# A change to a kernel

A Trainium2 kernel in Tile for eight cores. Each change is traced through the code before it is run; then its result is given, and at the end why.

## The inputs

From the reference program:

~~~python
D_MODEL = 1024
BATCH = 1
SEQ = 256
DEPTH = 1
HEAD_DIM = 64
N_HEADS_DSA = (D_MODEL // 2) // HEAD_DIM
N_HEADS_MOBA = (D_MODEL // 2) // HEAD_DIM
W_DSA = N_HEADS_DSA * HEAD_DIM
W_MOBA = N_HEADS_MOBA * HEAD_DIM
N_IDX_HEADS = 4
IDX_DIM = 64
DSA_TOPK = 256
MOBA_BLOCK = 256
MOBA_TOPK = 3
D_FF = ((8 * D_MODEL // 3 + 255) // 256) * 256
D_PLE = 256
ROPE_THETA = 10000.0
EPS = 1e-6
DSA_Q_BLOCK = 128
MOBA_Q_BLOCK = 16
IN_SPLITS = (W_DSA, HEAD_DIM, HEAD_DIM, N_IDX_HEADS * IDX_DIM, IDX_DIM, N_IDX_HEADS,
             W_MOBA, W_MOBA, W_MOBA)
N_IN = sum(IN_SPLITS)
kernel_name = "hymba_dsa_moba_hybrid_layer"
_drawn_inputs = setup_float32
def setup_float32(seed: int = 0) -> dict:
    key = jax.random.key(0)
    ks = jax.random.split(key, 16)
    f32 = jnp.float32
    nrm = lambda k, shape, fan_in: jax.random.normal(k, shape, f32) * (fan_in ** -0.5)
    gain = lambda k, n: 1.0 + 0.02 * jax.random.normal(k, (DEPTH, n), f32)
    return {
        "x": jax.random.normal(ks[0], (BATCH, SEQ, D_MODEL), f32),
        "p": jax.random.normal(ks[1], (DEPTH, BATCH, SEQ, D_PLE), f32),
        "g_attn": gain(ks[2], D_MODEL),
        "w_in": nrm(ks[3], (DEPTH, D_MODEL, N_IN), D_MODEL),
        "g_idx_k": gain(ks[4], IDX_DIM),
        "w_out": nrm(ks[5], (DEPTH, W_DSA + W_MOBA, D_MODEL), W_DSA + W_MOBA),
        "g_ffn": gain(ks[6], D_MODEL),
        "w_gate": nrm(ks[7], (DEPTH, D_MODEL, D_FF), D_MODEL),
        "w_up": nrm(ks[8], (DEPTH, D_MODEL, D_FF), D_MODEL),
        "w_down": nrm(ks[9], (DEPTH, D_FF, D_MODEL), D_FF),
        "g_ple": gain(ks[10], D_MODEL),
        "w_ple_gate": nrm(ks[11], (DEPTH, D_MODEL, D_MODEL), D_MODEL),
        "w_ple_proj": nrm(ks[12], (DEPTH, D_PLE, D_MODEL), D_PLE),
        "g_final": 1.0 + 0.02 * jax.random.normal(ks[13], (D_MODEL,), f32),
    }
def setup_float32(seed=0):
    import zlib
    import numpy as np
    out = dict(_drawn_inputs(seed))
    spreads = {}
    factors = {'g_attn': 2.886, 'g_idx_k': 4.099, 'g_ffn': 4.084, 'g_ple': 8.0, 'g_final': 2.734}
    for name, (base, spread) in spreads.items():
        noise = np.random.default_rng([zlib.crc32(name.encode()), seed]).standard_normal(out[name].shape)
        drawn = base * np.exp(spread * noise) if base else spread * noise
        out[name] = __import__('jax').numpy.asarray(drawn.astype(out[name].dtype))
    for name, factor in factors.items():
        out[name] = (out[name] * factor).astype(out[name].dtype)
    return out
def setup_inputs():
    return {k: jnp.asarray(v).astype(jnp.bfloat16) for k, v in setup_float32(0).items()}
~~~

## The kernel

This version passes the check below. Parts that the changes do not touch are left out, as marked.

~~~python
import ml_dtypes
import numpy as np
import concourse.bass as bass
from concourse import mybir
BF = mybir.dt.bfloat16
F32 = mybir.dt.float32
ACTF = mybir.ActivationFunctionType
ALU = mybir.AluOpType
AX = mybir.AxisListType
W8 = ("core_a", "core_b", "hbm")
GROUPS = [list(range(8))]
EPS = 1e-6
NEG = -1.0e30
MARK = -3.0e38
def input_shard_spec():
    return {
        "w_gate": (None, None, W8),
        "w_up": (None, None, W8),
        "w_down": (None, W8, None),
        "p": (None, None, W8, None),
    }
def dchunk(c):
    return 2 * (c % 4) + c // 4
def _tables():
    half = 32
    inv = 10000.0 ** (-np.arange(half, dtype=np.float64) / half)
    ang = np.arange(256, dtype=np.float64)[:, None] * inv[None, :]
# ... lines 28 to 42 stand in the diff
    with tc.manual_schedule(engines={ET.PE, ET.DVE, ET.Activation, ET.Pool, ET.SP}):
        _body(tc, ins, outs)
# ... lines 45 to 53 stand in the diff
    with tc.sbuf_pool(name="sb", bufs=1) as sb, tc.psum_pool(name="ps", bufs=7) as pp, \
            tc.psum_pool(name="pw", bufs=1) as pw:
        def st(shape, dt, name):
            return sb.tile(shape, dt, name=name)
        def bank(shape, dt, name):
            return pp.tile(shape, dt, name=name, tag="bank")
        dma, adma = nc.sync.dma_start, nc.scalar.dma_start
        wr = ins["w_in"][0].rearrange("(k p) n -> p k n", p=128)
# ... lines 62 to 92 stand in the diff
        wd = st([128, 3, 1024], BF, "wd")
        wpp = st([128, 2, 1024], BF, "wpp")
        wpg = st([128, 8, 1024], BF, "wpg")
        e4 = st([4, 128], BF, "e4")
        gfin = st([4, 256], BF, "gfin")
        pown = st([32, 256], BF, "pown")
        wov = ins["w_out"][0].rearrange("(a h d) n -> a d h n", a=2, d=64)
        wgv = ins["w_gate"][0].rearrange("(k p) n -> p k n", p=128)
        wuv = ins["w_up"][0].rearrange("(k p) n -> p k n", p=128)
        wpv = ins["w_ple_gate"][0].rearrange("(k p) n -> p k n", p=128)
        hist = []
        def bulk(out, in_, after=None):
            i = dma(out=out, in_=in_)
            if len(hist) >= 2:
                tc.add_manual_dep(i.ins, hist[-2].ins.name, SYNC, reason="bulk load throttle")
            if after is not None:
                tc.add_manual_dep(i.ins, after.ins.name, SYNC, reason="bulk load start")
            hist.append(i)
        for hf in range(2):
            for a in (1, 0):
                bulk(wo[64 * (1 - a):64 * (1 - a) + 64, 4 * hf:4 * hf + 4], wov[a, :, 4 * hf:4 * hf + 4])
        for hf in range(2):
            bulk(wg[:, 4 * hf:4 * hf + 4], wgv[:, 4 * hf:4 * hf + 4])
            bulk(wu[:, 4 * hf:4 * hf + 4], wuv[:, 4 * hf:4 * hf + 4])
        bulk(wd[:, 0:2], ins["w_down"][0, 0:256, :].rearrange("(c p) n -> p c n", p=128))
        bulk(wd[0:96, 2], ins["w_down"][0, 256:352, :])
        dma(out=e4[:], in_=d_e4[:, :])
        dma(out=gfin[:], in_=ins["g_final"].rearrange("(q n) -> q n", q=4))
        dma(out=pown[:], in_=ins["p"][0, 0])
        bulk(wpp[:], ins["w_ple_proj"][0].rearrange("(k p) n -> p k n", p=128))
        wz = st([128, 512], BF, "wz")
        V.memset(wz[:], 0.0)
        ident = st([128, 128], BF, "ident")
        P.memset(ident[:], 0.0)
        P.affine_select(out=ident[:], in_=ident[:], pattern=[[-1, 128]], compare_op=ALU.not_equal,
                        fill=1.0, base=0, channel_multiplier=1)
        idf = st([128, 128], F32, "idf")
# ... lines 130 to 144 stand in the diff
                T.matmul(wps[:, 0:w], wz[:, 0:128], wz[:, 0:w], start=True, stop=True)
        warm(7)
        gps = bank([128, 8], BF, "gps")
        T.transpose(gps[:], gT24[0:8], ident[0:8, 0:8])
        gT = st([128, 24], F32, "gT")
        V.tensor_copy(out=gT[:, 0:8], in_=gps[:])
# ... lines 151 to 158 stand in the diff
            for hf in range(2):
                tp = bank([128, 4, 128], BF, "tp")
                tps[i, hf] = tp
                for k in range(4):
                    kx = 4 * hf + k
                    T.transpose(tp[:, k], x[:, i, 128 * kx:128 * kx + 128], ident[:])
        def evac_x(i, hf, eng):
            o = xR[:, 4 * hf:4 * hf + 4, 128 * i:128 * i + 128]
            if eng is V:
                V.tensor_copy(out=o, in_=tps[i, hf][:])
            else:
# ... lines 170 to 192 stand in the diff
            P.tensor_tensor(out=gtab[:, i, 64:96], in0=rtab[:, i, 64:96], in1=gik[:, 32:64], op=ALU.mult)
# ... lines 194 to 223 stand in the diff
                    for h in range(4):
# ... lines 225 to 336 stand in the diff
            V.max(out=m8[:], in_=cur[0][:])
            nxt = st([128, 256], F32, f"work{rd}")
# ... lines 339 to 407 stand in the diff
            for s in range(2):
                T.transpose(dtp[:, s], ds[e].pn[:, 128 * s:128 * s + 128], ident[:])
            dT = st([128, 2, 128], BF, f"dT{e}")
            if e == 0:
                S.activation(out=dT[:], in_=dtp[:], func=ACTF.Copy)
# ... lines 413 to 423 stand in the diff
                T.matmul(hps[32 * q:32 * q + 32, :], yT[:, h], wo[:, h, 256 * q:256 * q + 256],
                         start=(h == 0), stop=(h == 7), tile_position=(0, 32 * q))
        warm(2)
        V.tensor_copy(out=gT[:, 8:24], in_=gps2[:, 8:24])
        hn = st([128, 256], F32, "hn")
        V.tensor_tensor(out=hn[:], in0=hps[:], in1=xq[:], op=ALU.add)
        def row_rstd(src, name, scale=1.0):
            jk = st([128, 256], F32, name + "jk")
            mq = st([128, 1], F32, name + "mq")
            S.activation(out=jk[:], in_=src, func=ACTF.Square, scale=1.0 / 32.0, accum_out=mq[:])
            gp = bank([128, 1], F32, name + "gp")
            T.matmul(gp[:], grp[:], mq[:], start=True, stop=True)
            me = st([128, 1], F32, name + "me")
            V.tensor_scalar(out=me[:], in0=gp[:], scalar1=EPS, scalar2=None, op0=ALU.add)
            rs = st([128, 1], F32, name + "rs")
            P.tensor_tensor(out=rs[:], in0=me[:], in1=mhalf[:, 0:1], op=ALU.pow)
            return rs
        r1 = row_rstd(hn[:], "h1")
        fn = st([128, 256], BF, "fn")
        V.tensor_scalar(out=fn[:], in0=hn[:], scalar1=r1[:], scalar2=None, op0=ALU.mult)
        warm(4)
        ftp = bank([128, 2, 128], BF, "ftp")
        for hf in range(2):
            T.transpose(ftp[:, hf], fn[:, 128 * hf:128 * hf + 128], ident[:])
        fT = st([128, 8, 32], BF, "fT")
        V.tensor_tensor(out=fT[:].rearrange("p (h q) t -> p h q t", h=2),
                        in0=ftp[:].rearrange("p h (q t) -> p h q t", q=4), in1=gain(8), op=ALU.mult)
        fA = st([128, 8, 256], BF, "fA")
        with tc.collective(replica_groups=GROUPS, shared_outs=[fA[:]], sems=1) as cc:
            inc = cc.remote_dma_broadcast_einops(fA[:], fT[:].rearrange("p c t -> p (c t)"),
                                                 remote_sem=cc.sems[0], repeat="R p f -> S p R f")
            cc.wait_inc(cc.sems[0], inc, acquire=[fA[:]])
        hb = st([128, 256], BF, "hb")
        V.tensor_copy(out=hb[:], in_=hn[:])
        ptp2 = bank([128, 2, 32], BF, "ptp2")
        for k in range(2):
            T.transpose(ptp2[:, k], pown[:, 128 * k:128 * k + 128], ident[0:32, 0:32])
        pTo = st([128, 2, 32], BF, "pTo")
        V.tensor_copy(out=pTo[:], in_=ptp2[:])
        gfp = bank([128, 256], F32, "gfp")
        T.matmul(gfp[:], e4[:], gfin[:], start=True, stop=True)
        gfb = st([128, 256], F32, "gfb")
        S.activation(out=gfb[:], in_=gfp[:], func=ACTF.Copy)
        ppp = bank([128, 256], F32, "ppp")
        for k in range(2):
            for q in range(4):
                T.matmul(ppp[32 * q:32 * q + 32, :], pTo[:, k], wpp[:, k, 256 * q:256 * q + 256],
                         start=(k == 0), stop=(k == 1), tile_position=(0, 32 * q))
        pps = st([128, 256], F32, "pps")
        S.activation(out=pps[:], in_=ppp[:], func=ACTF.Copy, scale=0.5)
        warm(8)
        fv = fA[:].rearrange("p R (c t) -> p c R t", c=8)
        act = st([128, 3, 256], BF, "act")
        MT = [(0, 128), (128, 128), (256, 96)]
        for mi, (m0, mn) in enumerate(MT):
            pg = bank([128, 256], F32, "pg")
            pu = bank([128, 256], F32, "pu")
            for k in range(8):
                mmi = T.matmul(pg[0:mn], wg[:, dchunk(k), m0:m0 + mn], fv[:, k], start=(k == 0), stop=(k == 7))
                if mi == 0 and k == 0:
                    for kk in range(4):
                        bulk(wpg[:, 2 * kk:2 * kk + 2], wpv[:, 2 * kk:2 * kk + 2], after=mmi)
            for k in range(8):
                T.matmul(pu[0:mn], wu[:, dchunk(k), m0:m0 + mn], fv[:, k], start=(k == 0), stop=(k == 7))
            th = st([128, 256], F32, f"th{mi}")
            S.activation(out=th[0:mn], in_=pg[0:mn], func=ACTF.Tanh, scale=0.5)
            sg = st([128, 256], F32, f"sg{mi}")
            V.scalar_tensor_tensor(out=sg[0:mn], in0=th[0:mn], scalar=1.0, in1=pg[0:mn], op0=ALU.add, op1=ALU.mult)
            V.scalar_tensor_tensor(out=act[0:mn, mi], in0=sg[0:mn], scalar=0.5, in1=pu[0:mn], op0=ALU.mult, op1=ALU.mult)
        sd = st([128, 8, 8, 32], BF, "sd")
        pds = [bank([128, 2, 256], F32, "pd") for _ in range(4)]
        for b in range(4):
            for j in range(2):
                d = dchunk(2 * b + j)
                for mi, (m0, mn) in enumerate(MT):
                    T.matmul(pds[b][:, j], wd[0:mn, mi, 128 * d:128 * d + 128], act[0:mn, mi], start=(mi == 0), stop=(mi == 2))
            o = sd[:].rearrange("p S c t -> p c S t")[:, 2 * b:2 * b + 2]
            i_ = pds[b][:].rearrange("p c (S t) -> p c S t", S=8)
            if b % 2 == 0:
                S.activation(out=o, in_=i_, func=ACTF.Copy)
# ... lines 504 to 506 left out
        with tc.collective(replica_groups=GROUPS, shared_outs=[rv[:]], sems=1) as cc:
            inc = cc.remote_dma_broadcast_einops(rv[:], sd[:].rearrange("p S c t -> p S (c t)"),
                                                 remote_sem=cc.sems[0], rearrange="R p S f -> S p R f")
            cc.wait_inc(cc.sems[0], inc, acquire=[rv[:]])
        dps = bank([128, 2, 128], F32, "dps")
        for hf in range(2):
            T.matmul(dps[:, hf], hb[:, 128 * hf:128 * hf + 128], ident[:], start=(hf == 0), stop=False)
        warm(10)
        for R in range(8):
            T.matmul(dps[:].rearrange("p a b -> p (a b)"), ident[:], rv[:, R], start=False, stop=(R == 7))
        sq = st([128, 8, 32], BF, "sq")
        S.activation(out=sq[:], in_=dps[:], func=ACTF.Square, scale=1.0 / 32.0)
        hgT = st([128, 8, 32], BF, "hgT")
        V.tensor_tensor(out=hgT[:].rearrange("p (h q) t -> p h q t", h=2),
                        in0=dps[:].rearrange("p h (q t) -> p h q t", q=4), in1=gain(16), op=ALU.mult)
        h2T = st([128, 256], BF, "h2T")
        S.activation(out=h2T[:], in_=dps[:], func=ACTF.Copy)
        msp = bank([128, 1], F32, "msp")
        zps = bank([128, 256], F32, "zps")
        for c in range(8):
            for q in range(4):
                T.matmul(msp[32 * q:32 * q + 32, :], sq[:, c], ones[:], start=(c == 0), stop=(c == 7),
                         tile_position=(0, 32 * q))
        for c in range(8):
            for q in range(4):
                T.matmul(zps[32 * q:32 * q + 32, :], hgT[:, c], wpg[:, dchunk(c), 256 * q:256 * q + 256],
                         start=(c == 0), stop=(c == 7), tile_position=(0, 32 * q))
        nps = bank([128, 256], F32, "nps")
        for hf in range(2):
            for q in range(4):
                c = hf * 4 + q
                T.matmul(nps[32 * q:32 * q + 32, 128 * hf:128 * hf + 128], h2T[:, 32 * c:32 * c + 32], ident[:],
                         start=True, stop=True, tile_position=(0, 32 * q))
        m2 = st([128, 1], F32, "m2")
        V.tensor_scalar(out=m2[:], in0=msp[:], scalar1=EPS, scalar2=4.0, op0=ALU.add, op1=ALU.mult)
        r2h = st([128, 1], F32, "r2h")
        P.tensor_tensor(out=r2h[:], in0=m2[:], in1=mhalf[:, 0:1], op=ALU.pow)
        tg = st([128, 256], F32, "tg")
        S.activation(out=tg[:], in_=zps[:], func=ACTF.Tanh, scale=r2h[:])
        warm(6)
        dl_ = st([128, 256], F32, "dl_")
        V.scalar_tensor_tensor(out=dl_[:], in0=tg[:], scalar=1.0, in1=pps[:], op0=ALU.add, op1=ALU.mult)
        h3 = st([128, 256], F32, "h3")
        V.tensor_tensor(out=h3[:], in0=nps[:], in1=dl_[:], op=ALU.add)
        r3 = row_rstd(h3[:], "h3")
        og = st([128, 256], BF, "og")
        V.scalar_tensor_tensor(out=og[:], in0=h3[:], scalar=r3[:], in1=gfb[:], op0=ALU.mult, op1=ALU.mult)
        oA = st([128, 8, 256], BF, "oA")
        with tc.collective(replica_groups=GROUPS, shared_outs=[oA[:]], sems=1) as cc:
            inc = cc.remote_dma_broadcast_einops(oA[:], og[:], remote_sem=cc.sems[0], repeat="R p f -> S p R f")
            cc.wait_inc(cc.sems[0], inc, acquire=[oA[:]])
        of = outs[0][0].rearrange("(R t) (q n) -> q t R n", t=32, q=4)
        for q in range(4):
            dma(out=of[q], in_=oA[32 * q:32 * q + 32])
~~~

## The check

Each version is built for the chip and then run in the instruction-level simulator with its race detector on. The run must end, and the outputs must be finite and agree with the reference within bounds. A version can fail by a data race, a semaphore race, a deadlock, NaN or inf, wrong values, a read of memory that it has not written, or a refusal by the build. The simulator fills memory that was never written with NaN and refuses most reads of bytes that still belong to an earlier tile. Tile gives a tile its slot at its first write; tiles of one tag take their slots in the order in which the code first writes them, while other ready work may be reordered; a deadlock over slots is found when the kernel is built.

## Change 1, to the kernel above

~~~diff
--- before.py
+++ after.py
@@ -28,15 +28,16 @@
     cos, sin = np.cos(ang), np.sin(ang)
     cs = np.concatenate([cos, cos, -sin, sin], axis=1).astype(np.float32)
     rows = cs.reshape(2, 128, 128).transpose(1, 0, 2).copy()
-    own = np.zeros((8, 4, 32, 128 + 256), np.float32)
+    own = np.zeros((8, 4, 32, 128), np.float32)
+    oc = np.zeros((8, 4, 32, 256), ml_dtypes.bfloat16)
     t = np.arange(256)
     causal = np.where(t[None, :] <= t[:, None], 0.0, NEG).astype(np.float32)
     for r in range(8):
-        own[r, :, :, 0:128] = cs[None, 32 * r:32 * r + 32]
-        own[r, :, :, 128:384] = causal[None, 32 * r:32 * r + 32]
+        own[r] = cs[None, 32 * r:32 * r + 32]
+        oc[r] = causal[None, 32 * r:32 * r + 32].astype(ml_dtypes.bfloat16)
     grp = (np.arange(128)[:, None] % 32 == np.arange(128)[None, :] % 32).astype(np.float32)
     e4 = (np.arange(4)[:, None] == np.arange(128)[None, :] // 32).astype(np.float32).astype(ml_dtypes.bfloat16)
-    return rows.reshape(128, 256), own.reshape(1024, 384), grp, e4
+    return rows.reshape(128, 256), own.reshape(1024, 128), oc.reshape(1024, 256), grp, e4
 def kernel(tc, ins, outs):
     nc = tc.nc
     ET = mybir.EngineType
@@ -45,9 +46,10 @@
 def _body(tc, ins, outs):
     nc = tc.nc
     V, S, P, T = nc.vector, nc.scalar, nc.gpsimd, nc.tensor
-    t_rows, t_own, t_grp, t_e4 = _tables()
+    t_rows, t_own, t_oc, t_grp, t_e4 = _tables()
     d_rows = nc.inline_tensor(t_rows, name="tab_rows")
     d_own = nc.inline_tensor(t_own, name="tab_own")
+    d_oc = nc.inline_tensor(t_oc, name="tab_oc")
     d_grp = nc.inline_tensor(t_grp, name="tab_grp")
     d_e4 = nc.inline_tensor(t_e4, name="tab_e4")
     SYNC = mybir.DependencyInfo(mybir.DependencyClass.Sync, mybir.DependencyReason.DATA)
@@ -62,31 +64,34 @@
         x = st([128, 2, 1024], BF, "x")
         wk = st([128, 8, 68], BF, "wk")
         gT24 = st([24, 128], BF, "gT24")
-        w1 = st([128, 8, 384], BF, "w1")
+        w1 = st([128, 8, 256], BF, "w1")
         rtab = st([128, 2, 128], F32, "rtab")
         gik = st([128, 64], BF, "gik")
         grp = st([128, 128], F32, "grp")
+        xq = st([128, 256], BF, "xq")
+        own = st([128, 128], F32, "own")
+        ocaus = st([128, 256], BF, "ocaus")
+        dma(out=wk[:], in_=wr[:, :, 896:964])
         adma(out=gT24[0:8], in_=ins["g_attn"][0].rearrange("(k p) -> k p", p=128))
-        adma(out=wk[:], in_=wr[:, :, 896:964])
         dma(out=x[:, 0], in_=ins["x"][0, 0:128, :])
-        dma(out=x[:, 1], in_=ins["x"][0, 128:256, :])
-        adma(out=gT24[8:16], in_=ins["g_ffn"][0].rearrange("(k p) -> k p", p=128))
-        adma(out=gT24[16:24], in_=ins["g_ple"][0].rearrange("(k p) -> k p", p=128))
+        adma(out=x[:, 1], in_=ins["x"][0, 128:256, :])
         pid = nc.sync.partition_id()
-        xq = st([128, 256], BF, "xq")
+        dma(out=rtab[:], in_=d_rows[:, :].rearrange("p (i c) -> p i c", i=2))
+        dma(out=gik[:], in_=ins["g_idx_k"][:, :].to_broadcast((128, 64)))
         for q in range(4):
             dma(out=xq[32 * q:32 * q + 32], in_=ins["x"][0, bass.ds(pid * 32, 32), 256 * q:256 * q + 256])
-        adma(out=w1[:, :, 128:384], in_=wr[:, :, 640:896])
-        own = st([128, 384], F32, "own")
+        dma(out=w1[:], in_=wr[:, :, 640:896])
         dma(out=own[:], in_=d_own[bass.ds(pid * 128, 128), :])
-        dma(out=rtab[:], in_=d_rows[:, :].rearrange("p (i c) -> p i c", i=2))
-        dma(out=gik[:], in_=ins["g_idx_k"][:, :].to_broadcast((128, 64)))
+        dma(out=ocaus[:], in_=d_oc[bass.ds(pid * 128, 128), :])
         dma(out=grp[:], in_=d_grp[:, :])
-        w4 = st([128, 8, 4, 64], BF, "w4")
-        dma(out=w4[:, :, 0, :], in_=wr[:, :, bass.ds(pid * 64, 64)])
-        for j in range(3):
-            dma(out=w4[:, :, 1 + j, :], in_=wr[:, :, bass.ds(pid * 64 + (964 + 512 * j), 64)])
-        dma(out=w1[:, :, 0:128], in_=wr[:, :, 512:640])
+        w6 = st([128, 8, 6, 64], BF, "w6")
+        dma(out=w6[:, :, 1], in_=wr[:, :, bass.ds(pid * 64, 64)])
+        dma(out=w6[:, :, 0], in_=wr[:, :, bass.ds(pid * 64 + 964, 64)])
+        dma(out=w6[:, :, 3:5].rearrange("p k j n -> p k (j n)"), in_=wr[:, :, 512:640])
+        dma(out=w6[:, :, 2], in_=wr[:, :, bass.ds(pid * 64 + 1476, 64)])
+        dma(out=w6[:, :, 5], in_=wr[:, :, bass.ds(pid * 64 + 1988, 64)])
+        dma(out=gT24[8:16], in_=ins["g_ffn"][0].rearrange("(k p) -> k p", p=128))
+        dma(out=gT24[16:24], in_=ins["g_ple"][0].rearrange("(k p) -> k p", p=128))
         wo = st([128, 8, 1024], BF, "wo")
         wg = st([128, 8, 352], BF, "wg")
         wu = st([128, 8, 352], BF, "wu")
@@ -130,15 +135,12 @@
         P.memset(idf[:], 0.0)
         P.affine_select(out=idf[:], in_=idf[:], pattern=[[-1, 128]], compare_op=ALU.not_equal,
                         fill=1.0, base=0, channel_multiplier=1)
-        mhalf = st([128, 2], F32, "mhalf")
+        mhalf = st([128, 4], F32, "mhalf")
         P.memset(mhalf[:], -0.5)
+        mone = st([128, 1], F32, "mone")
+        P.memset(mone[:], -1.0)
         ones = st([128, 1], BF, "ones")
         P.memset(ones[:], 1.0)
-        caus = st([128, 2, 256], BF, "caus")
-        P.memset(caus[:], 0.0)
-        for i in range(2):
-            P.affine_select(out=caus[:, i], in_=caus[:, i], pattern=[[-1, 256]], compare_op=ALU.is_ge,
-                            fill=NEG, base=128 * i, channel_multiplier=1)
         wps = pw.tile([128, 512], F32, name="wps")
         def warm(n, w=512):
             for _ in range(n):
@@ -151,8 +153,10 @@
         wkf = st([128, 8, 64], F32, "wkf")
         wkh = st([128, 8, 64], BF, "wkh")
         wkl = st([128, 8, 64], BF, "wkl")
-        V.tensor_tensor(out=wkf[:], in0=wk[:, :, 0:64], in1=gT[:, 0:8].unsqueeze(2).to_broadcast((128, 8, 64)), op=ALU.mult)
-        V.tensor_copy(out=wkh[:], in_=wkf[:])
+        gbc = gT[:, 0:8].unsqueeze(2).to_broadcast((128, 8, 64))
+        P.tensor_tensor(out=wkf[:], in0=wk[:, :, 0:64], in1=gbc, op=ALU.mult)
+        V.tensor_tensor(out=wkh[:], in0=wk[:, :, 0:64], in1=gbc, op=ALU.mult)
+        V.tensor_tensor(out=wkl[:], in0=wkf[:], in1=wkh[:], op=ALU.subtract)
         xR = st([128, 8, 256], BF, "xR")
         tps = {}
         for i in range(2):
@@ -170,23 +174,13 @@
                 S.activation(out=o, in_=tps[i, hf][:], func=ACTF.Copy)
         junk = st([128, 1024], F32, "junk")
         junk2 = st([128, 1024], F32, "junk2")
-        junk3 = st([128, 256], F32, "junk3")
         ms = st([128, 2], F32, "ms")
-        mso = st([128, 1], F32, "mso")
         S.activation(out=junk[:], in_=x[:, 0], func=ACTF.Square, scale=1.0 / 32.0, accum_out=ms[:, 0:1])
         evac_x(0, 0, V)
-        V.tensor_tensor(out=wkl[:], in0=wkf[:], in1=wkh[:], op=ALU.subtract)
         evac_x(0, 1, V)
         evac_x(1, 0, S)
+        evac_x(1, 1, V)
         S.activation(out=junk2[:], in_=x[:, 1], func=ACTF.Square, scale=1.0 / 32.0, accum_out=ms[:, 1:2])
-        evac_x(1, 1, V)
-        S.activation(out=junk3[:], in_=xq[:], func=ACTF.Square, scale=1.0 / 32.0, accum_out=mso[:])
-        mse = st([128, 2], F32, "mse")
-        rst = st([128, 2], F32, "rst")
-        P.tensor_scalar(out=mse[:], in0=ms[:], scalar1=EPS, scalar2=None, op0=ALU.add)
-        P.tensor_tensor(out=rst[:], in0=mse[:], in1=mhalf[:], op=ALU.pow)
-        r2 = st([128, 2], F32, "r2")
-        P.tensor_tensor(out=r2[:], in0=rst[:], in1=rst[:], op=ALU.mult)
         gtab = st([128, 2, 192], F32, "gtab")
         for i in range(2):
             P.tensor_tensor(out=gtab[:, i, 0:64], in0=rtab[:, i, 0:64], in1=gik[:], op=ALU.mult)
@@ -194,30 +188,28 @@
             P.tensor_tensor(out=gtab[:, i, 96:128], in0=rtab[:, i, 96:128], in1=gik[:, 0:32], op=ALU.mult)
         P.tensor_tensor(out=gtab[:, :, 128:192], in0=gtab[:, :, 0:64], in1=gtab[:, :, 64:128], op=ALU.add)
         tpo = bank([128, 2, 128], BF, "tpo")
-        for hf in range(2):
-            T.transpose(tpo[:, hf], xq[:, 128 * hf:128 * hf + 128], ident[:])
-        gps2 = bank([128, 24], BF, "gps2")
-        T.transpose(gps2[:], gT24[:], ident[0:24, 0:24])
         xTf = st([128, 8, 32], F32, "xTf")
         xTo = st([128, 8, 32], BF, "xTo")
         xTl = st([128, 8, 32], BF, "xTl")
         def gain(lo):
             return gT[:, lo:lo + 8].rearrange("p (q h) -> p h q", h=2).unsqueeze(3).to_broadcast((128, 2, 4, 32))
+        kips = [bank([128, 64], F32, f"kip{i}") for i in range(2)]
+        def kip_mm(i):
+            for k in range(8):
+                for j, w_ in enumerate((wkh, wkl)):
+                    T.matmul(kips[i][:], xR[:, k, 128 * i:128 * i + 128], w_[:, k],
+                             start=(k == 0 and j == 0), stop=(k == 7 and j == 1))
+        kip_mm(0)
+        for hf in range(2):
+            T.transpose(tpo[:, hf], xq[:, 128 * hf:128 * hf + 128], ident[:])
+        kip_mm(1)
         V.tensor_tensor(out=xTf[:].rearrange("p (h q) t -> p h q t", h=2),
                         in0=tpo[:].rearrange("p h (q t) -> p h q t", q=4), in1=gain(0), op=ALU.mult)
         V.tensor_copy(out=xTo[:], in_=xTf[:])
         V.tensor_tensor(out=xTl[:], in0=xTf[:], in1=xTo[:], op=ALU.subtract)
-        kip = bank([128, 2, 64], F32, "kip")
-        for i in range(2):
-            for k in range(8):
-                for j, w_ in enumerate((wkh, wkl)):
-                    T.matmul(kip[:, i], xR[:, k, 128 * i:128 * i + 128], w_[:, k],
-                             start=(k == 0 and j == 0), stop=(k == 7 and j == 1))
-        gso = bank([128, 1], F32, "gso")
-        T.matmul(gso[:], grp[:], mso[:], start=True, stop=True)
         qip = bank([128, 64], F32, "qip")
         wip = bank([128, 1], F32, "wip")
-        for ps_, wf in ((qip, lambda d, h: w1[:, d, 128 + 64 * h:192 + 64 * h]),
+        for ps_, wf in ((qip, lambda d, h: w1[:, d, 64 * h:64 + 64 * h]),
                         (wip, lambda d, h: wk[:, d, 64 + h:65 + h])):
             for k in range(8):
                 for j, xs in enumerate((xTo, xTl)):
@@ -225,112 +217,125 @@
                         T.matmul(ps_[32 * h:32 * h + 32, :], xs[:, k], wf(dchunk(k), h),
                                  start=(k == 0 and j == 0), stop=(k == 7 and j == 1), tile_position=(0, 32 * h))
         xT = st([128, 8, 256], BF, "xT")
-        for k in range(8):
+        for k in range(2):
             S.activation(out=xT[:, k], in_=xR[:, k], func=ACTF.Copy, scale=gT[:, k:k + 1])
         bst = st([128, 2, 6], F32, "bst")
         mv = st([128, 2, 2], F32, "mv")
-        for i in range(2):
-            V.bn_stats(out=bst[:, i], in_=kip[:, i])
-        for i in range(2):
-            V.bn_aggr(out=mv[:, i], in_=bst[:, i])
-        kv = st([128, 2], F32, "kv")
+        me = st([128, 4], F32, "me")
+        em = st([128, 2], F32, "em")
+        rs4 = st([128, 4], F32, "rs4")
         ka_ = st([128, 2, 64], F32, "ka_")
         kb_ = st([128, 2, 64], F32, "kb_")
         kz = st([128, 2, 64], F32, "kz")
         kc = st([128, 2, 64], F32, "kc")
         nm = st([128, 2], F32, "nm")
-        for i in range(2):
-            V.tensor_scalar(out=kv[:, i:i + 1], in0=mv[:, i, 1:2], scalar1=r2[:, i:i + 1], scalar2=EPS, op0=ALU.mult, op1=ALU.add)
-        krs = st([128, 2], F32, "krs")
-        P.tensor_tensor(out=krs[:], in0=kv[:], in1=mhalf[:], op=ALU.pow)
-        P.tensor_tensor(out=krs[:], in0=krs[:], in1=rst[:], op=ALU.mult)
-        mseo = st([128, 1], F32, "mseo")
-        rso = st([128, 1], F32, "rso")
-        V.tensor_scalar(out=mseo[:], in0=gso[:], scalar1=EPS, scalar2=None, op0=ALU.add)
-        P.tensor_tensor(out=rso[:], in0=mseo[:], in1=mhalf[:, 0:1], op=ALU.pow)
-        V.tensor_tensor(out=ka_[:], in0=kip[:], in1=gtab[:, :, 0:64], op=ALU.mult)
-        V.tensor_tensor(out=kb_[:, :, 0:32], in0=kip[:, :, 32:64], in1=gtab[:, :, 64:96], op=ALU.mult)
-        V.tensor_tensor(out=kb_[:, :, 32:64], in0=kip[:, :, 0:32], in1=gtab[:, :, 96:128], op=ALU.mult)
+        def kprep(i):
+            V.bn_stats(out=bst[:, i], in_=kips[i][:])
+            V.bn_aggr(out=mv[:, i], in_=bst[:, i])
+        def krot(i):
+            z = kips[i]
+            V.tensor_tensor(out=ka_[:, i], in0=z[:], in1=gtab[:, i, 0:64], op=ALU.mult)
+            V.tensor_tensor(out=kb_[:, i, 0:32], in0=z[:, 32:64], in1=gtab[:, i, 64:96], op=ALU.mult)
+            V.tensor_tensor(out=kb_[:, i, 32:64], in0=z[:, 0:32], in1=gtab[:, i, 96:128], op=ALU.mult)
+        kprep(0)
+        kprep(1)
+        V.tensor_scalar(out=me[:, 0:2], in0=ms[:], scalar1=EPS, scalar2=None, op0=ALU.add)
+        V.tensor_scalar(out=em[:], in0=me[:, 0:2], scalar1=EPS, scalar2=None, op0=ALU.mult)
+        V.tensor_tensor(out=me[:, 2:4], in0=mv[:, :, 1], in1=em[:], op=ALU.add)
+        P.tensor_tensor(out=rs4[:], in0=me[:], in1=mhalf[:], op=ALU.pow)
+        rst, krs = rs4[:, 0:2], rs4[:, 2:4]
+        krot(0)
+        krot(1)
         V.tensor_scalar(out=nm[:], in0=mv[:, :, 0], scalar1=-1.0, scalar2=None, op0=ALU.mult)
         V.tensor_tensor(out=kz[:], in0=ka_[:], in1=kb_[:], op=ALU.add)
+        for i in range(2):
+            V.scalar_tensor_tensor(out=kc[:, i], in0=gtab[:, i, 128:192], scalar=nm[:, i:i + 1], in1=kz[:, i], op0=ALU.mult, op1=ALU.add)
+        qis = st([128, 64], F32, "qis")
         qa_ = st([128, 64], F32, "qa_")
         qb_ = st([128, 64], F32, "qb_")
         qio = st([128, 64], F32, "qio")
         wis = st([128, 1], F32, "wis")
-        for i in range(2):
-            V.scalar_tensor_tensor(out=kc[:, i], in0=gtab[:, i, 128:192], scalar=nm[:, i:i + 1], in1=kz[:, i], op0=ALU.mult, op1=ALU.add)
+        S.activation(out=qis[:], in_=qip[:], func=ACTF.Copy)
         dg = st([128, 2, 128], F32, "dg")
         for i in range(2):
-            V.tensor_scalar(out=dg[:, i], in0=idf[:], scalar1=krs[:, i:i + 1], scalar2=None, op0=ALU.mult)
-        V.scalar_tensor_tensor(out=qa_[:], in0=qip[:], scalar=rso[:], in1=own[:, 0:64], op0=ALU.mult, op1=ALU.mult)
-        V.scalar_tensor_tensor(out=qb_[:, 0:32], in0=qip[:, 32:64], scalar=rso[:], in1=own[:, 64:96], op0=ALU.mult, op1=ALU.mult)
-        V.scalar_tensor_tensor(out=qb_[:, 32:64], in0=qip[:, 0:32], scalar=rso[:], in1=own[:, 96:128], op0=ALU.mult, op1=ALU.mult)
-        V.tensor_scalar(out=wis[:], in0=wip[:], scalar1=rso[:], scalar2=0.0625, op0=ALU.mult, op1=ALU.mult)
-        V.tensor_tensor(out=qio[:], in0=qa_[:], in1=qb_[:], op=ALU.add)
-        warm(4)
+            S.activation(out=dg[:, i], in_=idf[:], func=ACTF.Copy, scale=krs[:, i:i + 1])
+        P.tensor_tensor(out=qa_[:], in0=qis[:], in1=own[:, 0:64], op=ALU.mult)
+        P.tensor_tensor(out=qb_[:, 0:32], in0=qis[:, 32:64], in1=own[:, 64:96], op=ALU.mult)
+        P.tensor_tensor(out=qb_[:, 32:64], in0=qis[:, 0:32], in1=own[:, 96:128], op=ALU.mult)
+        P.tensor_tensor(out=qio[:], in0=qa_[:], in1=qb_[:], op=ALU.add)
+        S.activation(out=wis[:], in_=wip[:], func=ACTF.Copy)
+        for k in range(2, 5):
+            S.activation(out=xT[:, k], in_=xR[:, k], func=ACTF.Copy, scale=gT[:, k:k + 1])
+        drs = st([128, 2, 128], F32, "drs")
+        for i in range(2):
+            V.tensor_scalar(out=drs[:, i], in0=idf[:], scalar1=rst[:, i:i + 1], scalar2=None, op0=ALU.mult)
+        for k in range(5, 8):
+            V.tensor_scalar(out=xT[:, k], in0=xR[:, k], scalar1=gT[:, k:k + 1], scalar2=None, op0=ALU.mult)
+        warm(2)
         itp = bank([64, 384], F32, "itp")
         for i in range(2):
             T.matmul(itp[:, 128 * i:128 * i + 128], kc[:, i], dg[:, i], start=True, stop=True)
         T.transpose(itp[:, 256:384], qio[:], idf[:])
         iT = st([64, 384], F32, "iT")
         V.tensor_copy(out=iT[:], in_=itp[:])
-        ocaus = st([128, 256], BF, "ocaus")
-        P.tensor_copy(out=ocaus[:], in_=own[:, 128:384])
+        tbp = bank([128, 2, 256], F32, "tbp")
+        for i in range(2):
+            for s in range(2):
+                T.matmul(tbp[:, s, 128 * i:128 * i + 128],
+                         rtab[:, i, 64 * s:64 * s + 64].unsqueeze(1).to_broadcast((128, 2, 64)),
+                         drs[:, i], start=True, stop=True)
         scp = bank([128, 256], F32, "scp")
         T.matmul(scp[:], iT[:, 256:384], iT[:, 0:256], start=True, stop=True)
         relw = st([128, 256], F32, "relw")
         V.tensor_scalar(out=relw[:], in0=scp[:], scalar1=0.0, scalar2=wis[:], op0=ALU.max, op1=ALU.mult)
-        kvp = bank([128, 2, 128], F32, "kvp")
-        hp = bank([128, 2, 256], F32, "hp")
-        def kvp_mm(i):
+        cs = st([128, 2, 256], F32, "cs")
+        S.activation(out=cs[:], in_=tbp[:], func=ACTF.Copy)
+        qT = st([128, 256], BF, "qT")
+        kT = st([128, 256], BF, "kT")
+        qp = bank([128, 2, 256], F32, "qp")
+        kp = bank([128, 2, 256], F32, "kp")
+        def head_mm(ps_, j0, swap):
             for k in range(8):
-                T.matmul(kvp[:, i], xT[:, k, 128 * i:128 * i + 128], w1[:, k, 0:128], start=(k == 0), stop=(k == 7))
-        def hp_mm(i):
-            for k in range(8):
-                T.matmul(hp[:, i], xT[:, k, 128 * i:128 * i + 128], w4[:, k], start=(k == 0), stop=(k == 7))
+                if not swap:
+                    T.matmul(ps_[:, 0], w6[:, k, j0:j0 + 2], xT[:, k], start=(k == 0), stop=(k == 7))
+                else:
+                    for c in range(4):
+                        lo = 32 * (1 - c % 2)
+                        T.matmul(ps_[32 * c:32 * c + 32, 1], w6[:, k, j0 + c // 2, lo:lo + 32], xT[:, k],
+                                 start=(k == 0), stop=(k == 7), tile_position=(0, 32 * c))
+        def head_rope(ps_, out, name):
+            raw = st([128, 2, 256], F32, name + "raw")
+            S.activation(out=raw[:], in_=ps_[:], func=ACTF.Copy)
+            pr_ = st([128, 2, 256], F32, name + "prd")
+            P.tensor_tensor(out=pr_[:], in0=raw[:], in1=cs[:], op=ALU.mult)
+            P.tensor_tensor(out=out, in0=pr_[:, 0], in1=pr_[:, 1], op=ALU.add)
+        head_mm(qp, 0, False)
         ssp = bank([128, 256], F32, "ssp")
         T.matmul(ssp[:], grp[:], relw[:], start=True, stop=False)
         T.matmul(ssp[:], ident[:], ocaus[:], start=False, stop=True)
-        hp_mm(0)
-        hp_mm(1)
-        kvp_mm(0)
-        kvp_mm(1)
-        qk = st([128, 2, 4, 64], F32, "qk")
-        va = st([128, 2, 64], BF, "va")
-        vb = st([128, 2, 64], BF, "vb")
-        for i in range(2):
-            S.activation(out=qk[:, i, 0], in_=hp[:, i, 0:64], func=ACTF.Copy, scale=rst[:, i:i + 1])
-        for i in range(2):
-            S.activation(out=qk[:, i, 1], in_=kvp[:, i, 0:64], func=ACTF.Copy, scale=rst[:, i:i + 1])
-        for i in range(2):
-            S.activation(out=qk[:, i, 2:4], in_=hp[:, i, 64:192], func=ACTF.Copy, scale=rst[:, i:i + 1])
-        for i in range(2):
-            S.activation(out=vb[:, i], in_=hp[:, i, 192:256], func=ACTF.Copy, scale=rst[:, i:i + 1])
-            S.activation(out=va[:, i], in_=kvp[:, i, 64:128], func=ACTF.Copy, scale=rst[:, i:i + 1])
-        ra = st([128, 2, 4, 64], F32, "ra")
-        rb = st([128, 2, 4, 64], F32, "rb")
-        qkr = st([128, 2, 4, 64], BF, "qkr")
-        for hh in range(2):
-            sl = slice(2 * hh, 2 * hh + 2)
-            bc = lambda lo, n: rtab[:, :, lo:lo + n].unsqueeze(2).to_broadcast((128, 2, 2, n))
-            P.tensor_tensor(out=ra[:, :, sl], in0=qk[:, :, sl], in1=bc(0, 64), op=ALU.mult)
-            P.tensor_tensor(out=rb[:, :, sl, 0:32], in0=qk[:, :, sl, 32:64], in1=bc(64, 32), op=ALU.mult)
-            P.tensor_tensor(out=rb[:, :, sl, 32:64], in0=qk[:, :, sl, 0:32], in1=bc(96, 32), op=ALU.mult)
-            P.tensor_tensor(out=qkr[:, :, sl], in0=ra[:, :, sl], in1=rb[:, :, sl], op=ALU.add)
-        qkT = st([64, 4, 256], BF, "qkT")
-        for hh in range(2):
-            qtp = bank([64, 2, 256], BF, "qtp")
-            for j in range(2):
-                for i in range(2):
-                    T.transpose(qtp[:, j, 128 * i:128 * i + 128], qkr[:, i, 2 * hh + j], ident[:])
-            S.activation(out=qkT[:, 2 * hh], in_=qtp[:, 0], func=ACTF.Copy, scale=0.125)
-            S.activation(out=qkT[:, 2 * hh + 1], in_=qtp[:, 1], func=ACTF.Copy)
-        qaR = st([64, 8, 32], BF, "qaR")
+        head_mm(qp, 0, True)
+        head_rope(qp, qT[:], "q")
+        qaR = st([128, 8, 32], BF, "qaR")
         yT = st([128, 8, 32], BF, "yT")
-        with tc.collective(replica_groups=GROUPS, shared_outs=[qaR[:]], sems=1) as cc:
-            inc = cc.remote_dma_broadcast_einops(qaR[:], qkT[:, 0].rearrange("p (S t) -> p S t", S=8),
+        with tc.collective(replica_groups=GROUPS, shared_outs=[qaR[64:128]], sems=1, stream="qa") as cc:
+            inc = cc.remote_dma_broadcast_einops(qaR[64:128], qT[64:128].rearrange("p (S t) -> p S t", S=8),
                                                  remote_sem=cc.sems[0], rearrange="R p S t -> S p R t")
-            cc.wait_inc(cc.sems[0], inc, acquire=[qaR[:]])
+            cc.wait_inc(cc.sems[0], inc, acquire=[qaR[64:128]])
+        head_mm(kp, 2, False)
+        head_mm(kp, 2, True)
+        head_rope(kp, kT[:], "k")
+        vp = bank([128, 2, 128], F32, "vp")
+        vab = st([128, 2, 128], BF, "vab")
+        for i in range(2):
+            for k in range(8):
+                T.matmul(vp[:, i], xT[:, k, 128 * i:128 * i + 128], w6[:, k, 4:6], start=(k == 0), stop=(k == 7))
+        for i in range(2):
+            S.activation(out=vab[:, i], in_=vp[:, i], func=ACTF.Copy, scale=rst[:, i:i + 1])
+        caus = st([128, 2, 256], BF, "caus")
+        P.memset(caus[:], 0.0)
+        for i in range(2):
+            P.affine_select(out=caus[:, i], in_=caus[:, i], pattern=[[-1, 256]], compare_op=ALU.is_ge,
+                            fill=NEG, base=128 * i, channel_multiplier=1)
         cur = [ssp]
         def topk_round(rd):
             m8 = st([128, 8], F32, f"m8_{rd}")
@@ -339,69 +344,70 @@
             V.match_replace(out=nxt[:], in_to_replace=m8[:], in_values=cur[0][:], imm_value=MARK)
             cur[0] = nxt
         class Softmax:
-            def __init__(self, lp, n, name):
-                self.lp, self.n, self.name = lp, n, name
+            def __init__(self, lp, mask, n, name):
+                self.lp, self.mask, self.n, self.name = lp, mask, n, name
             def max(self):
                 self.nb = st([128, 1], F32, self.name + "nb")
-                V.tensor_reduce(out=self.nb[:], in_=self.lp, axis=AX.X, op=ALU.max, negate=True)
+                self.ml = st([128, self.n], F32, self.name + "l")
+                V.tensor_tensor_reduce(out=self.ml[:], in0=self.lp, in1=self.mask, scale=-0.125, scalar=3.0e38,
+                                       op0=ALU.add, op1=ALU.min, accum_out=self.nb[:])
             def exp(self):
                 self.pr = st([128, self.n], BF, self.name + "p")
                 self.sm = st([128, 1], F32, self.name + "s")
-                S.activation(out=self.pr[:], in_=self.lp, func=ACTF.Exp, bias=self.nb[:], accum_out=self.sm[:])
-            def norm(self):
+                S.activation(out=self.pr[:], in_=self.ml[:], func=ACTF.Exp, scale=-1.0, bias=self.nb[:],
+                             accum_out=self.sm[:])
+            def norm(self, eng):
                 self.ri = st([128, 1], F32, self.name + "r")
-                V.reciprocal(out=self.ri[:], in_=self.sm[:])
                 self.pn = st([128, self.n], BF, self.name + "pn")
-                V.tensor_scalar(out=self.pn[:], in0=self.pr[:], scalar1=self.ri[:], scalar2=None, op0=ALU.mult)
+                if eng is V:
+                    V.reciprocal(out=self.ri[:], in_=self.sm[:])
+                    V.tensor_scalar(out=self.pn[:], in0=self.pr[:], scalar1=self.ri[:], scalar2=None, op0=ALU.mult)
+                else:
+                    P.tensor_tensor(out=self.ri[:], in0=self.sm[:], in1=mone[:], op=ALU.pow)
+                    S.activation(out=self.pn[:], in_=self.pr[:], func=ACTF.Copy, scale=self.ri[:])
         mb = []
         for i in range(2):
             n = 128 * (i + 1)
             lp = bank([128, 256], F32, "lp")
-            T.matmul(lp[:, 0:n], qkT[:, 2, 128 * i:128 * i + 128], qkT[:, 3, 0:n], start=True, stop=False)
-            T.matmul(lp[:, 0:n], ident[:], caus[:, i, 0:n], start=False, stop=True)
-            mb.append(Softmax(lp[:, 0:n], n, f"mb{i}"))
-        for rd in range(7):
-            topk_round(rd)
-        mb[0].max()
-        mb[1].max()
-        mb[0].exp()
-        mb[1].exp()
-        topk_round(7)
-        mb[0].norm()
+            T.matmul(lp[:, 0:n], qT[0:64, 128 * i:128 * i + 128], kT[0:64, 0:n], start=True, stop=True)
+            mb.append(Softmax(lp[:, 0:n], caus[:, i, 0:n], n, f"mb{i}"))
         sbias = st([128, 256], BF, "sbias")
-        V.tensor_scalar(out=sbias[:], in0=cur[0][:], scalar1=-2.0e38, scalar2=NEG, op0=ALU.is_gt, op1=ALU.mult)
-        mb[1].norm()
-        dls = []
         ds = []
         for e in range(2):
             dl = bank([128, 256], F32, "dl")
-            T.matmul(dl[:], qaR[:, 4 * e:4 * e + 4], qkT[:, 1], start=True, stop=False)
-            T.matmul(dl[:], ident[:], ocaus[:], start=False, stop=False)
-            dls.append(dl)
-            ds.append(Softmax(dl[:], 256, f"ds{e}"))
-        for e in range(2):
-            T.matmul(dls[e][:], ident[:], sbias[:], start=False, stop=True)
+            T.matmul(dl[:], qaR[64:128, 4 * e:4 * e + 4], kT[64:128], start=True, stop=False)
+            T.matmul(dl[:], ident[:], ocaus[:], start=False, stop=True)
+            ds.append(Softmax(dl[:], sbias[:], 256, f"ds{e}"))
+        for rd in range(8):
+            topk_round(rd)
+            if rd in (5, 6):
+                mb[rd - 5].max()
+        V.tensor_scalar(out=sbias[:], in0=cur[0][:], scalar1=-2.0e38, scalar2=NEG, op0=ALU.is_gt, op1=ALU.mult)
+        for i in range(2):
+            mb[i].exp()
+        for i in range(2):
+            mb[i].norm(S)
         ptp = bank([128, 3, 128], BF, "ptp")
         T.transpose(ptp[:, 0], mb[0].pn[:, 0:128], ident[:])
         T.transpose(ptp[:, 1], mb[1].pn[:, 0:128], ident[:])
         T.transpose(ptp[:, 2], mb[1].pn[:, 128:256], ident[:])
         pT = st([128, 3, 128], BF, "pT")
+        S.activation(out=pT[:], in_=ptp[:], func=ACTF.Copy)
+        ybp = bank([64, 256], F32, "ybp")
+        T.matmul(ybp[:], vab[:, 0, 64:128], pT[:, 0:2], start=True, stop=False)
+        T.matmul(ybp[:, 128:256], vab[:, 1, 64:128], pT[:, 2], start=False, stop=True)
+        ybs = st([64, 8, 32], BF, "ybs")
+        S.activation(out=ybs[:], in_=ybp[:], func=ACTF.Copy)
+        ybR = yT[0:64]
+        with tc.collective(replica_groups=GROUPS, shared_outs=[ybR], sems=1, stream="yb") as cc:
+            inc = cc.remote_dma_broadcast_einops(ybR, ybs[:], remote_sem=cc.sems[0], rearrange="R p S t -> S p R t")
+            cc.wait_inc(cc.sems[0], inc, acquire=[ybR])
         ds[0].max()
         ds[1].max()
         ds[0].exp()
-        V.tensor_copy(out=pT[:], in_=ptp[:])
-        ybp = bank([64, 256], F32, "ybp")
-        T.matmul(ybp[:], vb[:, 0], pT[:, 0:2], start=True, stop=False)
-        T.matmul(ybp[:, 128:256], vb[:, 1], pT[:, 2], start=False, stop=True)
-        ybs = st([64, 8, 32], BF, "ybs")
-        ds[0].norm()
-        V.tensor_copy(out=ybs[:], in_=ybp[:])
         ds[1].exp()
-        ybR = yT[0:64]
-        with tc.collective(replica_groups=GROUPS, shared_outs=[ybR], sems=1) as cc:
-            inc = cc.remote_dma_broadcast_einops(ybR, ybs[:], remote_sem=cc.sems[0], rearrange="R p S t -> S p R t")
-            cc.wait_inc(cc.sems[0], inc, acquire=[ybR])
-        ds[1].norm()
+        ds[0].norm(V)
+        ds[1].norm(V)
         yap = bank([128, 2, 128], F32, "yap")
         for e in range(2):
             dtp = bank([128, 2, 128], BF, "dtp")
@@ -413,11 +419,13 @@
             else:
                 V.tensor_copy(out=dT[:], in_=dtp[:])
             for s in range(2):
-                T.matmul(yap[64:128, e], va[:, s], dT[:, s], start=(s == 0), stop=(s == 1), tile_position=(0, 64))
+                T.matmul(yap[64:128, e], vab[:, s, 0:64], dT[:, s], start=(s == 0), stop=(s == 1), tile_position=(0, 64))
             if e == 0:
                 S.activation(out=yT[64:128, 0:4], in_=yap[64:128, 0], func=ACTF.Copy)
             else:
                 V.tensor_copy(out=yT[64:128, 4:8], in_=yap[64:128, 1])
+        gps2 = bank([128, 24], BF, "gps2")
+        T.transpose(gps2[:], gT24[:], ident[0:24, 0:24])
         hps = bank([128, 256], F32, "hps")
         for h in range(8):
             for q in range(4):
~~~

### Trace

1. The diff in order.
- Tables: `own` shrinks to 128 F32 columns; the causal part becomes BF table `oc` (1024 by 256).
- Loads: `w1` has 256 columns; `w6` [128,8,6,64] replaces `w4`; `ocaus` comes by DMA; queues are shuffled.
- Constants: `mhalf` [128,4], new `mone`; `caus` moves later.
- Key index: `wkf` on Pool, `wkh` direct, `kips` in two banks, own-row statistics removed, `rs4` merges two pow results.
- Index query: raw `qis`, `wis`; `drs` and `tbp` make rotary tables `cs` transposed.
- Heads: `qp`, `kp`, `vp` banks; `qT`, `kT`, `vab`; `qaR` lives on partitions 64-127 with `stream="qa"`.
- Softmax: a masked `tensor_tensor_reduce`, `norm(eng)`; the yb collective gets `stream="yb"`.
- `gps2` moves behind `yap`.

2. Weight columns. The splits start at 0 (DSA q), 512 (k), 576 (v), 640 (index q), 896 (index k), 960 (index weights), 964, 1476 and 1988 (MoBA q, k, v). `w6[...,1]` is DSA q, `w6[...,0]` MoBA q, `3:5` DSA k and v, `2` MoBA k, `5` MoBA v. `head_mm(qp, 0, ...)` puts MoBA q on partitions 0-63 and DSA q on 64-127; `head_mm(kp, 2, ...)` takes slots 2 and 3, so the k halves match. `vp` takes `4:6`: DSA v in columns 0:64, MoBA v in 64:128, as `vab[:, s, 0:64]` and `vab[:, 0, 64:128]` read. All six slots are written. `w1` now starts at 640, and `w1[:, d, 64 * h:64 + 64 * h]` lost its 128 offset accordingly.

3. Is the rotation right? In the swap pass c=0 takes `lo`=32, c=1 takes 0, and c=3 takes head `j0+1`, `lo`=0. So `ps_[:, 1]` holds the other half of each head. `tbp[m, s, t]` is the sum over p of `rtab[p,i,64s+m]` times `drs[p,t]`, a diagonal of `rst`; hence table times rstd. Columns are [cos, cos, -sin, sin]: low half a·cos − b·sin, high half b·cos + a·sin. Correct, with the row norm included. The stationary repeats 64 columns with step 0; it is a read along the free dimension, and dim 0 still steps whole rows. The Trainium skill (SBUF) only restricts dim 0.

4. Accumulation bits in `qp` and `kp`. Each is [128,2,256] F32, exactly 2 KiB. The unswapped group ends at k=7 before the swap starts. Within the swap, c=0..3 write quadrants 0..3, each with its own start at k=0. The Trainium skill (PSUM) gives the zero region as bank times written quadrants, so these four groups are independent; clearing bits leaves the data in half 0. `vp`: i=0 closes before i=1 starts. `tbp` and `itp` pieces are single matmuls. `kips` are now separate banks. `ssp` interleaves with `qp` but in its own bank.

5. Slots: seven for tag `bank`. First writes run gps, four tp, kip0, tpo (seven), kip1 (takes gps's, free after the `gT` copy), qip, wip, itp, tbp, scp, qp, ssp, kp, vp, lp, lp, dl, dl, ptp, ybp, then the yap tiles. kip1 waits for a copy already queued on Vector. qip and wip take tp slots, whose evacuations on Vector and Scalar do not depend on later TensorE work; itp and tbp take the other two. scp, qp, ssp and later tiles need kip0, tpo, kip1 and qip back; `krot`, `xTf` and `qis` precede any dependence on them. At the last dl, ssp, lp0, lp1, dl0, dl1 can be live, plus kp and vp: seven. kp is freed by `kraw` before lp can be computed, since lp needs `kT`; vp is freed by `vab`. ptp needs `mb` norms, which follow the max reads that free lp. No cycle.

6. Engine order cycles. Vector: `xTl`, `kprep`, `me`, `krot`, `kc`, `drs`, `xT` 5-7, `iT`, `relw`, rounds. Scalar: `xT` 0-1, `qis`, `dg` (needs Pool `rs4`, which needs Vector `me`), `wis`, `xT` 2-4, `cs`, `qraw`, `kraw`, `vab`, `mb` exp. Pool: `gtab`, `rs4`, `qio`, rope q, rope k, `caus`, the pow in `norm(S)`. Apart from loads and Pool's own work, each of these Pool items waits at most on earlier Scalar or Vector items. Does `mb[0].max()` at rd=5 close a cycle? It needs lp0 and `caus`, neither needing rounds. dl waits on TensorE for `qaR` before ptp, but the send reads only `qT`, produced before. Every core sends before it waits. Closed.

7. Index selection without the own-row rstd. Scores lose rso squared and 0.0625, positive factors of the query row; the top-k order per row is unchanged, and `ssp` is used only for it. `krs`: before, (var/me+EPS)^-1/2 times me^-1/2; now (var+EPS·me)^-1/2, identical. `em` is me times EPS, `me[:, 2:4]` written before the pow, `mhalf` four wide.

8. Softmax. `ml` is taken as (lp+mask)·(-0.125), with the minimum starting at 3e38: `nb` is minus the scaled maximum. `exp(-ml + nb)` gives the old softmax; 0.125 left `qT`. Two masks sum to -2e30, finite. `sbias` is passed as an address before being written, but Vector writes it after round 7, before `ds[0].max()`. `ocaus` is already in dl. One operand is PSUM and one SBUF, as the Trainium skill requires at most one from PSUM. The argument meaning of this instruction's `scale` is not settled by the skill; the code is self-consistent in all its uses.

9. Operand rules. Pool reads `qis`, `own`, `raw`, `cs`, `wk`, `gT`, `sm`, `mone`: all SBUF. `dl` takes `qaR[64:128]` and `kT[64:128]`, both starting at 64, an allowed row tile. Its follow-up with `ident` covers all rows into the same bank: can it collide as a different row tile? Rows 64-127 are common to both, so they are not disjoint row tiles. The preceding lp with rows 0-63 is in another live bank.

10. Collectives. `qaR` lower half is never written and never read. `yT[0:64]` and `yT[64:128]` are disjoint. Each collective keeps its own `sems=1` and its acquire. What `stream` does inside the builder is not printed; destinations and semaphores differ, so no shared object appears.

11. Moved reads. `gps2` reads `gT24`, whose rows 8:24 are loaded on sync; the `gT[:, 8:24]` copy follows it and precedes `gain(8)`. `rst` is now an address inside `rs4`, sliced validly. Removed names (`va`, `vb`, `qkT`, `w4`, `rso`) have no printed reader left. SBUF growth is a few KiB.

12. Weighing: no fault survives. The riskiest access is the `dl` matmul on partitions 64-127 of `qaR`, ordered by `cc.wait_inc(cc.sems[0], inc, acquire=[qaR[64:128]])`. Residual doubt lies in `stream` and `tensor_tensor_reduce`. The forecast is a pass.

Verdict before the run: it passes the check (chance of passing: 77 in 100).

### Result

The version was refused by the build.

~~~text
AssertionError: matmul: the stationary operand (lhsT) lowers to [[256, 128], [0, 2], [1, 64]], which must be a [K, M] pattern with exactly one free dimension (got 3 dims including the partition dim); slice or rearrange lhsT so its free dims merge (the compiler back end: "RHS AP can only have one free dimension")
~~~

## Trying a fix

The build refuses a stationary operand that lowers to [[256, 128], [0, 2], [1, 64]]. The change adds it for `tbp`: `rtab[:, i, 64 * s:64 * s + 64].unsqueeze(1).to_broadcast((128, 2, 64))`. Row pitch 256 is `rtab`'s 2 x 128 floats, [0, 2] is the broadcast, and [1, 64] the table columns. A step of 0 cannot merge with 64 unit steps, so two free dims remain where one is allowed. The repair tried here supplies 128 adjacent columns holding the 64 values twice. A Pool copy beside the `gtab` work fills `rtt`, leaving each `tbp` matmul's output and flags unchanged. The other printed multi-dim stationary operands, `w6[:, k, j0:j0 + 2]` and `qaR[64:128, 4 * e:4 * e + 4]`, are contiguous and merge.

~~~diff
--- before.py
+++ after.py
@@ -188,4 +188,8 @@
             P.tensor_tensor(out=gtab[:, i, 96:128], in0=rtab[:, i, 96:128], in1=gik[:, 0:32], op=ALU.mult)
         P.tensor_tensor(out=gtab[:, :, 128:192], in0=gtab[:, :, 0:64], in1=gtab[:, :, 64:128], op=ALU.add)
+        rtt = st([128, 2, 2, 128], F32, "rtt")
+        for j in range(2):
+            P.tensor_copy(out=rtt[:, :, :, 64 * j:64 * j + 64],
+                          in_=rtab[:].rearrange("p i (s n) -> p i s n", s=2))
         tpo = bank([128, 2, 128], BF, "tpo")
         xTf = st([128, 8, 32], F32, "xTf")
@@ -283,5 +287,5 @@
             for s in range(2):
                 T.matmul(tbp[:, s, 128 * i:128 * i + 128],
-                         rtab[:, i, 64 * s:64 * s + 64].unsqueeze(1).to_broadcast((128, 2, 64)),
+                         rtt[:, i, s],
                          drs[:, i], start=True, stop=True)
         scp = bank([128, 256], F32, "scp")
~~~

`rtt[:, i, s]` is 128 contiguous floats, one free dim, with the same values as the broadcast. The two Pool copies read only `rtab`, for which Pool already waits, and precede `rs4`, so no wait cycle forms. The table adds 2 KiB per partition, and the printed tiles leave room. What remains is a fault that the refusal hid, behind `tbp`: `tensor_tensor_reduce`, the swapped column tiles or `stream`. A pass is more likely than not. Chance of passing: 66 in 100.

The patched version passed the check.

The run confirms that with `rtt` as stationary operand the version builds, and that the run ends without a race and with values within bounds; the patched version was not run on a chip. The patch cures the fault for the check and keeps the rotary product on TensorE. It gives up reading `rtab` directly in the `tbp` matmuls: a 2 KiB tile per partition and two Pool copies ahead of `rs4` are added. Repeating the columns in the table of `_tables()` is another place, untested.

## Why change 1 failed

The rule that decides is the one in the build's message: a stationary operand is a [K, M] pattern with exactly one free dimension. For two free dimensions to merge, the outer step must equal the inner step times the inner count. A repeat of a run of columns has an outer step of 0 and never meets that.

Before the change `rtab` never went to TensorE. Its broadcast view `bc` was only an input of `P.tensor_tensor`, an elementwise operand to which this rule does not apply.

On a chip. The build refuses this version, so no program exists and nothing reaches a chip.

The trace in hindsight. Step 3 went wrong. It reached the exact operand, saying "The stationary repeats 64 columns with step 0; it is a read along the free dimension", and closed by saying that dim 0 still steps whole rows and that the skill only restricts dim 0. That SBUF rule concerns which partitions an operand reaches; it does not settle how many free dimensions a stationary operand may have. The step took the absence of another known restriction as permission. Writing out the step and count pairs from the printed shape would have shown a pair that cannot merge.

Step 9 listed operand rules but passed over this new operand. Step 12 then wrote that no fault survives and placed its doubt on the `dl` matmul, `stream` and `tensor_tensor_reduce`; the message names none of them, and the patched version passes with all three unchanged.

Step 5 overstates "seven" at the last dl: its own account frees kp before the first lp can be computed, so ssp, vp, the two lp and the two dl are at most six; either way seven slots suffice.

Step 4's remark that the `tbp` pieces are single matmuls holds for accumulation but says nothing about operand legality.

To carry over. When a change gives a matmul a broadcast or multi-index view as stationary operand, write out its step and count pairs and check that the free dimensions merge into one; a step-0 repeat over a run of columns does not.
